# A change to a kernel

A Trainium2 kernel in raw Bass. Each change is traced through the code before it is run; then its result is given, and at the end why.

## The inputs

From the reference program:

~~~python
D_MODEL = 1024
BATCH = 1
SEQ = 1024
DEPTH = 1
DEC_BATCH = 8
DEC_SEQ = 4
PAST_LEN = 8192
PAGE_SIZE = 128
D_A = D_MODEL // 2
H_A = 4
DK = D_A // H_A
DV = D_A // H_A
D_B = D_MODEL - D_A
POOL_WINDOWS = (2, 4, 8, 16)
POOL_GROUP = D_B // len(POOL_WINDOWS)
POOL_HIST = max(POOL_WINDOWS) - 1
D_MIX = D_A + D_B
D_IN = 4 * D_A + D_B
CHUNK = 64
N_EXPERTS = 32
TOP_K = 4
D_FF = 1024
SWIGLU_LIMIT = 7.0
SWIGLU_ALPHA = 1.702
EPS = 1e-6
kernel_name = "hymba_hgrn2_pool_moe_adaln_step"
_drawn_inputs = setup_inputs
def setup_inputs(seed: int = 0) -> dict:
    key = jax.random.key(seed)
    ks = jax.random.split(key, 24)
    f32 = jnp.float32
    nrm = lambda k, shp, s: jax.random.normal(k, shp, f32) * s
    return {
        "x_prompt": nrm(ks[0], (BATCH, SEQ, D_MODEL), 1.0),
        "x_sample": nrm(ks[1], (DEC_BATCH, DEC_SEQ, D_MODEL), 1.0),
        "state_hgrn": nrm(ks[2], (DEPTH, DEC_BATCH, H_A, DK, DV), 0.5),
        "state_pool": nrm(ks[3], (DEPTH, DEC_BATCH, POOL_HIST, D_B), 1.0),
        "c_prompt": nrm(ks[4], (BATCH, D_MODEL), 1.0),
        "c_sample": nrm(ks[5], (DEC_BATCH, D_MODEL), 1.0),
        "w_ada": nrm(ks[6], (DEPTH, D_MODEL, 6 * D_MODEL), 0.5 * D_MODEL ** -0.5),
        "b_ada": nrm(ks[7], (DEPTH, 6 * D_MODEL), 0.02),
        "norm1": 1.0 + nrm(ks[8], (DEPTH, D_MODEL), 0.02),
        "norm2": 1.0 + nrm(ks[9], (DEPTH, D_MODEL), 0.02),
        "w_in": nrm(ks[10], (DEPTH, D_MODEL, D_IN), D_MODEL ** -0.5),
        "lower_bounds": nrm(ks[11], (DEPTH + 1, D_A), 0.5),
        "hgrn_norm": 1.0 + nrm(ks[12], (DEPTH, H_A, DV), 0.02),
        "w_pool": nrm(ks[13], (DEPTH, len(POOL_WINDOWS), POOL_GROUP, POOL_GROUP), POOL_GROUP ** -0.5),
        "pool_scale": 1.0 + nrm(ks[14], (DEPTH, D_B), 0.1),
        "w_out": nrm(ks[15], (DEPTH, D_MIX, D_MODEL), D_MIX ** -0.5),
        "w_router": nrm(ks[16], (DEPTH, D_MODEL, N_EXPERTS), D_MODEL ** -0.5),
        "b_router": nrm(ks[17], (DEPTH, N_EXPERTS), 0.01),
        "w_gu": nrm(ks[18], (DEPTH, N_EXPERTS, D_MODEL, 2 * D_FF), D_MODEL ** -0.5),
        "b_gu": nrm(ks[19], (DEPTH, N_EXPERTS, 2 * D_FF), 0.02),
        "w_down": nrm(ks[20], (DEPTH, N_EXPERTS, D_FF, D_MODEL), D_FF ** -0.5),
        "b_down": nrm(ks[21], (DEPTH, N_EXPERTS, D_MODEL), 0.02),
        "final_norm": 1.0 + nrm(ks[22], (D_MODEL,), 0.02),
    }
def setup_inputs(seed=0):
    import zlib
    import numpy as np
    out = dict(_drawn_inputs(seed))
    spreads = {}
    factors = {'norm1': 3.156,
     'norm2': 3.0,
     'hgrn_norm': 5.531,
     'b_router': 20.056,
     'b_gu': 8.0,
     'b_down': 42.403,
     'final_norm': 7.897}
    for name, (base, spread) in spreads.items():
        noise = np.random.default_rng([zlib.crc32(name.encode()), seed]).standard_normal(out[name].shape)
        drawn = base * np.exp(spread * noise) if base else spread * noise
        out[name] = __import__('jax').numpy.asarray(drawn.astype(out[name].dtype))
    for name, factor in factors.items():
        out[name] = (out[name] * factor).astype(out[name].dtype)
    return out
~~~

## The kernel

This version passes the check below. Parts that the changes do not touch are left out, as marked.

~~~python
from contextlib import ExitStack
import concourse.bass as bass
from concourse import mybir
F32 = mybir.dt.float32
F32R = mybir.dt.float32r
I32 = mybir.dt.int32
U32 = mybir.dt.uint32
ALU = mybir.AluOpType
ACT = mybir.ActivationFunctionType
AX = mybir.AxisListType.X
P = 128
D = 1024
KT = D // P
H = 4
HW = H * P
D_IN = 4 * HW + HW
WINDOWS = (2, 4, 8, 16)
HIST = max(WINDOWS) - 1
NTOK = 1024
NB, TS = 8, 4
NS = NB * TS
TILES = NTOK // P
NT = NTOK + NS
NC = 1 + NB
MODS = 6
SH1, SC1, G1, SH2, SC2, G2 = range(MODS)
E = 32
TOPK = 4
FF = 1024
FT = FF // P
LIMIT = 7.0
ALPHA = 1.702
EPS = 1e-6
ITEM = 256
REGION = -(-NT // ITEM) * ITEM
SLOTS = E * REGION
ITEMS = E + NT * TOPK // ITEM
SIZES = (128, 144, 160, 176, 192, 224, 256)
IDLE = len(SIZES)
BLOCKS = (1, 2, 4, 8, 16, 32, 64)
BLOCKS_S = (1, 2)
class Signals(dict):
    def __init__(self, nc, phase):
        super().__init__()
        self.nc, self.phase = nc, phase
    def __missing__(self, name):
        self[name] = self.nc.alloc_semaphore(f"{self.phase}_{name}")
        return self[name]
    def clear(self):
        self.nc.clear_and_free_semaphores(list(self.values()))
        self.nc.all_engine_barrier()
def modulation(nc, a, scratch):
    NP = MODS * D // 512
    BUF = 3
    s = Signals(nc, "ada")
    with ExitStack() as ctx:
        def sb(name, shape, dt=F32):
            return ctx.enter_context(nc.sbuf_tensor(name, shape, dt))
# ... lines 59 to 66 left out
        pt = ctx.enter_context(nc.psum_tensor("pt", [P, 512], F32))
        pm = [ctx.enter_context(nc.psum_tensor(f"pm{j}", [P, 512], F32)) for j in range(BUF)]
# ... lines 69 to 71 left out
        def _(sp):
            sp.dma_start(c9[0:1, :], a["c_prompt"]).then_inc(s["c_in"], 16)
            sp.dma_start(c9[1:NC, :], a["c_sample"]).then_inc(s["c_in"], 16)
            with sp.Fori(0, NP // BUF) as i:
                for j in range(BUF):
                    sp.wait_ge(s[f"w_free{j}"], i + 1)
                    sp.wait_ge(s[f"mod_free{j}"], i + 1)
                    cols = bass.ds((i * BUF + j) * 512, 512)
                    sp.dma_start(wada[j][:, :, :], w_view[:, :, cols]).then_inc(s[f"w_in{j}"], 16)
                    sp.dma_start(bada[j][:, :], a["b_ada"][0:1, cols].broadcast_to([NC, 512])).then_inc(s[f"b_in{j}"], 16)
        @block.gpsimd
        def _(pool):
            pool.memset(ident[:, :], 0.0).then_inc(s["ident0"], 1)
            pool.wait_ge(s["ident0"], 1)
            pool.affine_select(out=ident[:, :], in_=ident[:, :], compare_op=ALU.not_equal, fill=1.0,
                               base=0, pattern=[[-1, P]], channel_multiplier=1).then_inc(s["ident"], 1)
            pool.memset(blank[:, :, 0], 0)
            pool.iota(blank[:, :, 1], [[1, SLOTS // P]], base=NT * TOPK, channel_multiplier=SLOTS // P).then_inc(s["blank"], 1)
            pool.wait_ge(s["blank"], 1)
            pool.dma_start(scratch["slots"].rearrange("(p n) c -> p n c", p=P), blank[:, :, :]).then_inc(s["list_out"], 16)
            pool.wait_ge(s["list_out"], 16)
# ... lines 93 to 111 left out
        def _(act):
            act.wait_ge(s["c_in"], 32)
            act.activation(sig[:, :], c9[:, :], ACT.Sigmoid).then_inc(s["c_sig"], 1)
            with act.Fori(0, NP // BUF) as i:
                for j in range(BUF):
                    act.wait_ge(s[f"mod{j}"], i + 1)
                    act.dma_start(scratch["mod"][:, bass.ds((i * BUF + j) * 512, 512)], modt[j][:, :]).then_inc(s[f"mod_out{j}"], 16)
            for j in range(BUF):
                act.wait_ge(s[f"mod_out{j}"], 16 * (NP // BUF) + 16)
# ... lines 121 to 137 left out
def mixing(nc, a, scratch, out, keep):
    s = Signals(nc, "mix")
    with ExitStack() as ctx:
        def sb(name, shape, dt=F32):
            return ctx.enter_context(nc.sbuf_tensor(name, shape, dt))
# ... lines 143 to 146 left out
        w_pool = sb("w_pool", [P, H, P])
# ... lines 148 to 171 left out
        f, q, k, lf, b, eb, qb, kend, dk = (sb(n, [P, HW]) for n in ("f", "q", "k", "lf", "b", "eb", "qb", "kend", "dk"))
        sgf, sgq = f, q
        v, gs = sb("v", [P, HW]), sb("gs", [P, HW])
        lev = [sb(f"lev{i}", [P, HW]) for i in range(2)]
        A = sb("A", [P, HW])
        S = sb("S", [P, HW])
# ... lines 178 to 181 left out
        pw1 = sb("pw1", [P, 5 * P])
# ... lines 183 to 206 left out
        pA, pB, pQ, pF, pV, pI, pG, pW = (ctx.enter_context(nc.psum_tensor(n, [P, 512], F32))
                                          for n in ("pA", "pB", "pQ", "pF", "pV", "pI", "pG", "pW"))
        flat_in = w_in[:, :, :].rearrange("p k n -> p (k n)")
        NBH = NB * H
# ... lines 211 to 223 left out
        def _(sp):
# ... lines 225 to 232 left out
            for j in range(5):
                sp.dma_start(w_in[:, :, j * HW:(j + 1) * HW],
                             a["w_in"][0].rearrange("(k p) n -> p k n", p=P)[:, :, j * HW:(j + 1) * HW]).then_inc(s["w_in"], 16)
            sp.dma_start(w_out[:, :, :], a["w_out"][0].rearrange("(k p) n -> p k n", p=P)).then_inc(s["w_in"], 16)
            sp.dma_start(w_pool[:, :, :], a["w_pool"][0].rearrange("g c d -> c g d")).then_inc(s["w_in"], 16)
            sp.dma_start(w_rt[:, :, :], a["w_router"][0].rearrange("(k p) n -> p k n", p=P)).then_inc(s["w_in"], 16)
            with sp.Fori(0, TILES) as t:
                sp.wait_ge(s["x_free"], t + 1)
                sp.dma_start(x[:, :], a["x_prompt"][0, bass.ds(t * P, P), :]).then_inc(s["x_in"], 16)
                sp.wait_ge(s["x1"], t + 1)
                sp.dma_start(scratch["x1"][bass.ds(t * P, P), :], x[:, :]).then_inc(s["x1_out"], 16)
                sp.wait_ge(s["h2"], t + 1)
                sp.dma_start(scratch["h2"][bass.ds(t * P, P), :], h[:, :]).then_inc(s["h2_out"], 16)
            sp.wait_ge(s["S"], TILES + 1)
            sp.dma_start(out["S_p"][0, 0].rearrange("h k v -> k h v"), S[:, :].rearrange("p (h v) -> p h v", h=H)).then_inc(s["st_out"], 16)
            sp.wait_ge(s["x_free"], TILES + 1)
            sp.wait_ge(s["h2_out"], 16 * (TILES + 1))
            sp.dma_start(x[0:NS, :], a["norm1"].broadcast_to([NS, D])).then_inc(s["rows_s"], 16)
            sp.dma_start(h[0:NS, :], a["norm2"].broadcast_to([NS, D])).then_inc(s["rows_s"], 16)
            for dst, m in adds:
                for j in range(NB):
                    sp.dma_start(dst[j * TS:(j + 1) * TS, :], mod[1 + j:2 + j, m * D:(m + 1) * D].broadcast_to([TS, D])).then_inc(s["rows_s"], 16)
            sp.wait_ge(s["rows_s_set"], 1)
            sp.dma_start(x[0:NS, :], a["x_sample"].rearrange("b t d -> (b t) d")).then_inc(s["x_in"], 16)
            sp.wait_ge(s["g_mm"], TILES + 1)
            sp.dma_start(S0, a["state_hgrn"][0].rearrange("b h k v -> k b h v")).then_inc(s["s0_in"], 16)
            sp.dma_start(hist, a["state_pool"][0].rearrange("b r c -> (b r) c")).then_inc(s["hist_in"], 16)
            sp.dma_start(out["H_s"][0, :, 0:HIST - TS, :], a["state_pool"][0, :, TS:HIST, :]).then_inc(s["st_out"], 16)
            sp.wait_ge(s["x1"], TILES + 1)
            sp.dma_start(scratch["x1"][NTOK:NT, :], x[0:NS, :]).then_inc(s["x1_out"], 16)
            sp.wait_ge(s["h2"], TILES + 1)
            sp.dma_start(scratch["h2"][NTOK:NT, :], h[0:NS, :]).then_inc(s["h2_out"], 16)
            sp.wait_ge(s["S_s"], NBH)
# ... lines 266 to 268 left out
            sp.wait_ge(s["tab_out"], 16)
            sp.wait_ge(s["st_out"], 16 * 3)
            sp.wait_ge(s["x1_out"], 16 * (TILES + 1))
            sp.wait_ge(s["h2_out"], 16 * (TILES + 2))
        def pe_tile(pe, t, T, G, blocks, sample):
            done = t + 1
            pe.wait_ge(s["h1"], done)
            for kt in range(KT):
                bank = (pA, pB)[kt // 4]
                last = pe.transpose(bank[:, (kt % 4) * T:(kt % 4 + 1) * T], h[0:T, kt * P:(kt + 1) * P], ident[0:T, 0:T])
            last.then_inc(s["hT_ps"], 1)
            pe.wait_ge(s["hT_lo"], done)
            pe.wait_ge(s["hT_hi"], done)
# ... lines 282 to 316 left out
                                     xl[:, m * T:(m + 1) * T], start=True, stop=True)
                last.then_inc(s["lvl_mm"], 1)
            pe.wait_ge(s["kend"], done)
            for m in range(H):
                last = pe.transpose(pW[0:T, m * P:(m + 1) * P], kend[:, m * T:(m + 1) * T], ident[:, :])
            last.then_inc(s["kT_ps"], 1)
            pe.wait_ge(s["pool_d"], done)
            for m in range(H):
                last = pe.matmul(pV[:, m * T:(m + 1) * T], w_pool[:, m, :], pw1[:, m * T:(m + 1) * T], start=True, stop=True)
            last.then_inc(s["pool_mm"], 1)
            pe.wait_ge(s["v"], done)
            pe.wait_ge(s["qb"], done)
            pe.wait_ge(s["lvl"], base + len(blocks) + 1)
            if not sample:
                pe.wait_ge(s["S"], done)
                for m in range(H):
# ... lines 333 to 335 left out
                pe.wait_ge(s["kT"], done)
                pe.wait_ge(s["gs"], done)
                for m in range(H):
                    last = pe.matmul(pG[:, m * P:(m + 1) * P], kT[0:T, m * P:(m + 1) * P], v[0:T, m * P:(m + 1) * P], start=True, stop=True)
                last.then_inc(s["S_mm"], 1)
            else:
# ... lines 342 to 350 left out
                pe.wait_ge(s["Vz"], 1)
                pe.wait_ge(s["gs"], done)
                for j in range(NB):
                    bank = (pG, pF)[j % 2]
                    if j >= 2:
                        pe.wait_ge(s["S_s"], H * (j - 1))
                    for m in range(H):
                        last = pe.matmul(bank[:, m * P:(m + 1) * P], kT[0:T, m * P:(m + 1) * P], Vz[:, j, m * P:(m + 1) * P], start=True, stop=True)
                    last.then_inc(s["S_s_mm"], 1)
            pe.wait_ge(s["o"], done)
            for m in range(H):
                last = pe.transpose(pA[:, m * T:(m + 1) * T], o[0:T, m * P:(m + 1) * P], ident[0:T, 0:T])
            last.then_inc(s["oT_ps"], 1)
            pe.wait_ge(s["oT"], done)
            pe.wait_ge(s["pool_y"], done)
            for n, bank in enumerate((pW, pQ)):
# ... lines 367 to 371 left out
            for kt in range(KT):
                bank = (pA, pB)[kt // 4]
                last = pe.transpose(bank[:, (kt % 4) * T:(kt % 4 + 1) * T], h[0:T, kt * P:(kt + 1) * P], ident[0:T, 0:T])
            last.then_inc(s["h2T_ps"], 1)
            pe.wait_ge(s["h2T_lo"], done)
            pe.wait_ge(s["h2T_hi"], done)
# ... lines 378 to 381 left out
            pe.matmul(pV[0:T, 0:E], tri[0:T, 0:T], chosen[0:T, :], start=True, stop=True)
            pe.matmul(pV[:, E:2 * E], ones[0:T, :], chosen[0:T, :], start=True, stop=True).then_inc(s["rank_mm"], 1)
        LV = len(BLOCKS) + 1
        @block.tensor
        def _(pe):
# ... lines 387 to 391 left out
            with pe.Fori(0, TILES) as t:
                pe_tile(pe, t, P, P, BLOCKS, False)
            pe.wait_ge(s["rank_used"], TILES)
            for m in range(H):
                last = pe.transpose(pB[:, m * P:(m + 1) * P], vx[:, m, HIST:HIST + P], ident[:, :])
# ... lines 397 to 399 left out
        def act_norm(act, src, T, col, done, tag):
            act.activation(junk[0:T, :], src, ACT.Square,
                           accum_out=ss[0:T, col:col + 1]).then_inc(s["ss" + tag], 1)
            act.wait_ge(s["ss" + tag], done)
            act.activation(rs[0:T, col:col + 1], ss[0:T, col:col + 1], ACT.Ln, scale=1.0 / D, bias=eps[0:T, :]).then_inc(s["ln" + tag], 1)
            act.wait_ge(s["ln" + tag], done)
            act.activation(rs[0:T, col:col + 1], rs[0:T, col:col + 1], ACT.Exp, scale=-0.5).then_inc(s["r" + tag], 1)
        def act_tile(act, t, T, G, blocks, sample):
            done = t + 1
            n = H * T
            act.wait_ge(s["x_in"], 16 * done if isinstance(t, int) else t * 16 + 16)
            act_norm(act, x[0:T, :], T, 0, done, "1")
            act.wait_ge(s["hT_ps"], done)
            act.activation(hT[:, 0:4 * T], pA[:, 0:4 * T], ACT.Copy).then_inc(s["hT_lo"], 1)
            act.wait_ge(s["f_mm"], done)
            act.activation(sgf[:, 0:n], pF[:, 0:n], ACT.Sigmoid).then_inc(s["sgf"], 1)
            act.wait_ge(s["q_mm"], done)
            act.activation(sgq[:, 0:n], pQ[:, 0:n], ACT.Sigmoid).then_inc(s["sgq"], 1)
            act.wait_ge(s["v_mm"], done)
            if not sample:
                act.wait_ge(s["carried"], done)
                act.activation(vx[:, :, HIST:HIST + T], pV[:, 0:n].rearrange("p (h t) -> p h t", h=H), ACT.Copy).then_inc(s["vx"], 1)
            act.wait_ge(s["i_mm"], done)
            act.activation(v[0:T, :], pI[0:T, :], ACT.Copy).then_inc(s["v"], 1)
            act.wait_ge(s["g_mm"], done)
            act.activation(gs[0:T, :], pG[0:T, :], ACT.Sigmoid).then_inc(s["sgg"], 1)
            if sample:
                act.activation(vtc, pV[:, 0:n], ACT.Copy).then_inc(s["vtc"], 1)
                act.activation(vxs[:, :, :, HIST:HIST + TS], pV[:, 0:n].rearrange("p (h b t) -> p h b t", h=H, b=NB), ACT.Copy)
                act.wait_ge(s["hist_ps"], 1)
                act.activation(vxs[:, :, :, 0:HIST], pB[:, 0:H * NB * HIST].rearrange("p (h b t) -> p h b t", h=H, b=NB), ACT.Copy).then_inc(s["vx"], 1)
                act.wait_ge(s["vrow_s_ps"], 1)
                act.activation(junk[0:NS, 0:HW], pA[0:NS, :], ACT.Copy).then_inc(s["vrow_s"], 1)
                act.wait_ge(s["vrow_s"], 1)
                for j in range(NB):
                    act.dma_start(out["H_s"][0, j, HIST - TS:HIST, :], junk[j * TS:(j + 1) * TS, 0:HW]).then_inc(s["vrow_out"], 16)
                act.wait_ge(s["vrow_out"], 16 + 16 * NB)
            act.wait_ge(s["f"], done)
            act.activation(lf[:, 0:n], f[:, 0:n], ACT.Ln).then_inc(s["lf"], 1)
            act.wait_ge(s["b"], done)
            act.activation(eb[:, 0:n], b[:, 0:n], ACT.Exp).then_inc(s["eb"], 1)
            act.wait_ge(s["dk"], done)
            act.activation(dk[:, 0:n], dk[:, 0:n], ACT.Exp).then_inc(s["ek"], 1)
            level = t * (LV - 1)
            for i in range(len(blocks)):
                act.wait_ge(s["dlev"], level + i + 1)
                act.activation(lev[i % 2][:, 0:n], lev[i % 2][:, 0:n], ACT.Exp).then_inc(s["elev"], 1)
            act.wait_ge(s["kT_ps"], done)
            act.activation(kT[0:T, :], pW[0:T, :], ACT.Copy).then_inc(s["kT"], 1)
            act.wait_ge(s["o_mm"], done)
            for m in range(H):
                last = act.activation(junk[0:T, m * P:(m + 1) * P], pI[0:T, m * P:(m + 1) * P], ACT.Square,
                                      accum_out=ss[0:T, 2 + m:3 + m])
            last.then_inc(s["sso"], 1)
            act.wait_ge(s["sso"], done)
            act.activation(rs[0:T, 2:2 + H], ss[0:T, 2:2 + H], ACT.Ln, scale=1.0 / P, bias=eps[0:T, :]).then_inc(s["lno"], 1)
            act.wait_ge(s["lno"], done)
            act.activation(rs[0:T, 2:2 + H], rs[0:T, 2:2 + H], ACT.Exp, scale=-0.5).then_inc(s["ro"], 1)
            act.wait_ge(s["oT_ps"], done)
            act.activation(mixT[:, 0:n], pA[:, 0:n], ACT.Copy).then_inc(s["oT"], 1)
            act.wait_ge(s["x1"], done)
            act_norm(act, x[0:T, :], T, 1, done, "2")
            act.wait_ge(s["h2T_ps"], done)
            act.activation(hT[:, 0:4 * T], pA[:, 0:4 * T], ACT.Copy).then_inc(s["h2T_lo"], 1)
            act.wait_ge(s["nmax"], done)
            act.activation(sm[0:T, 1:5], top[0:T, 0:TOPK], ACT.Exp, bias=sm[0:T, 0:1], accum_out=sm[0:T, 5:6]).then_inc(s["etop"], 1)
        @block.scalar
        def _(act):
            act.wait_ge(s["lbd"], 1)
            act.activation(lb[:, :], lbd[:, :], ACT.Sigmoid).then_inc(s["lb"], 1)
            act.wait_ge(s["consts"], 1)
            with act.Fori(0, TILES) as t:
                act_tile(act, t, P, P, BLOCKS, False)
            act.wait_ge(s["vrow_ps"], 1)
            act.activation(junk[:, 0:HW], pB[:, :], ACT.Copy).then_inc(s["vrow"], 1)
            act.wait_ge(s["vrow"], 1)
            act.dma_start(out["H_p"][0, 0], junk[P - HIST:P, 0:HW]).then_inc(s["vrow_out"], 16)
            act.wait_ge(s["vrow_out"], 16)
            act_tile(act, TILES, NS, TS, BLOCKS_S, True)
        def halves(ap, B):
            w = ap.rearrange("p (j two c) -> p j two c", two=2, c=B)
            return w[:, :, 0, :], w[:, :, 1, :], w[:, :, 0, B - 1:B]
        def dve_tile(dve, t, T, G, blocks, sample):
            done = t + 1
            n = H * T
            dve.wait_ge(s["r1"], done)
            if not sample:
                dve.wait_ge(s["h2_out"], t * 16 + 16)
            dve.scalar_tensor_tensor(out=h[0:T, :], in0=x[0:T, :], scalar=rs[0:T, 0:1], in1=mul1[0:T, :], op0=ALU.mult, op1=ALU.mult).then_inc(s["h0"], 1)
            dve.wait_ge(s["h0"], done)
            dve.tensor_tensor(h[0:T, :], h[0:T, :], add1[0:T, :], ALU.add).then_inc(s["h1"], 1)
            dve.wait_ge(s["hT_ps"], done)
# ... lines 492 to 497 left out
            dve.tensor_tensor(q[:, 0:n], sgq[:, 0:n], pQ[:, 0:n], ALU.mult).then_inc(s["q"], 1)
            dve.wait_ge(s["lf"], done)
            rmask = reset_s if sample else reset
            dve.tensor_tensor_scan(b[:, 0:n], rmask[:, 0:n], lf[:, 0:n], 0.0, ALU.mult, ALU.add).then_inc(s["b"], 1)
            dve.wait_ge(s["b"], done)
            bg = b[:, 0:n].rearrange("p (g c) -> p g c", c=G)
            dve.tensor_tensor(dk[:, 0:n].rearrange("p (g c) -> p g c", c=G), bg[:, :, G - 1:G].broadcast_to([P, n // G, G]), bg, ALU.subtract).then_inc(s["dk"], 1)
            dve.wait_ge(s["sgg"], done)
            dve.tensor_tensor(gs[0:T, :], gs[0:T, :], pG[0:T, :], ALU.mult).then_inc(s["gs"], 1)
            base = t * LV
            def take(i):
                dve.wait_ge(s["lvl_mm"], base + i + 1)
                if i:
                    dve.wait_ge(s["lvl"], base + i)
                dve.sem_inc(s["met"], 1)
                mask = ident if i == 0 else masks[i - 1]
                dve.copy_predicated(A[0:T, 0:n].rearrange("p (h t) -> p h t", h=H),
                                    mask[0:T, 0:T].bitcast(I32).unsqueeze(1).broadcast_to([T, H, T]),
                                    (pQ if i == 0 else lvl_ps[i % 2])[0:T, 0:n].rearrange("p (h t) -> p h t", h=H)).then_inc(s["lvl"], 1)
# ... lines 517 to 524 left out
                    take(0)
                if i >= 2:
                    take(i - 1)
            take(len(blocks) - 1)
            take(len(blocks))
            if not sample:
                dve.wait_ge(s["S_mm"], done)
                for m in range(H):
                    last = dve.scalar_tensor_tensor(out=S[:, m * P:(m + 1) * P], in0=S[:, m * P:(m + 1) * P], scalar=eb[:, (m + 1) * T - 1:(m + 1) * T],
                                                    in1=pG[:, m * P:(m + 1) * P], op0=ALU.mult, op1=ALU.add)
                last.then_inc(s["S"], 1)
            dve.wait_ge(s["ro"], done)
            dve.wait_ge(s["gn"], done)
# ... lines 538 to 540 left out
            last.then_inc(s["o"], 1)
            dve.wait_ge(s["pool_mm"], done)
            for m in range(H):
                last = dve.tensor_scalar(mixT[:, n + m * T:n + (m + 1) * T], pV[:, m * T:(m + 1) * T], cols[:, 2 * H + m:2 * H + m + 1], None, ALU.mult)
# ... lines 545 to 562 left out
            dve.tensor_tensor(h[0:T, :], h[0:T, :], add2[0:T, :], ALU.add).then_inc(s["h2"], 1)
            dve.wait_ge(s["h2T_ps"], done)
            dve.tensor_copy(hT[:, 4 * T:8 * T], pB[:, 0:4 * T]).then_inc(s["h2T_hi"], 1)
            dve.wait_ge(s["router_mm"], done)
            dve.tensor_tensor(lg[0:T, :], pI[0:T, 0:E], b_rt[0:T, :], ALU.add).then_inc(s["lg"], 1)
            dve.wait_ge(s["lg"], done)
            dve.sem_inc(s["met"], 1)
# ... lines 570 to 594 left out
            dve.wait_ge(s["pd_kept"], done)
            dve.tensor_tensor(pos[0:T, :], pV[0:T, 0:E], slot0[0:T, :], ALU.add).then_inc(s["pos"], 1)
            dve.wait_ge(s["pos"], done)
            dve.tensor_tensor(hot[0:T, :].rearrange("p (c e) -> p c e", c=TOPK), hot[0:T, :].rearrange("p (c e) -> p c e", c=TOPK),
                              pos[0:T, :].unsqueeze(1).broadcast_to([T, TOPK, E]), ALU.mult).then_inc(s["hotpos"], 1)
            dve.tensor_tensor(slot0[:, :], slot0[:, :], pV[:, E:2 * E], ALU.add).then_inc(s["rank_used"], 1)
            dve.wait_ge(s["hotpos"], done)
            dve.tensor_reduce(slotf[0:T, :], hot[0:T, :].rearrange("p (c e) -> p c e", c=TOPK), AX, ALU.add).then_inc(s["slotf"], 1)
# ... lines 603 to 608 left out
        def _(dve):
# ... lines 610 to 623 left out
            dve.scalar_tensor_tensor(out=mul1[:, :], in0=mul1[:, :], scalar=1.0, in1=x[:, :], op0=ALU.add, op1=ALU.mult)
            dve.scalar_tensor_tensor(out=mul2[:, :], in0=mul2[:, :], scalar=1.0, in1=h[:, :], op0=ALU.add, op1=ALU.mult).then_inc(s["x_free"], 1)
            dve.wait_ge(s["x_free"], 1)
            dve.wait_ge(s["consts"], 1)
            with dve.Fori(0, TILES) as t:
                dve_tile(dve, t, P, P, BLOCKS, False)
                dve.wait_ge(s["x1_out"], t * 16 + 16)
                dve.sem_inc(s["x_free"], 1)
            dve.wait_ge(s["rows_s"], 16 * (2 + 5 * NB))
            dve.scalar_tensor_tensor(out=mul1[0:NS, :], in0=mul1[0:NS, :], scalar=1.0, in1=x[0:NS, :], op0=ALU.add, op1=ALU.mult)
            dve.scalar_tensor_tensor(out=mul2[0:NS, :], in0=mul2[0:NS, :], scalar=1.0, in1=h[0:NS, :], op0=ALU.add, op1=ALU.mult).then_inc(s["rows_s_set"], 1)
            dve.wait_ge(s["rows_s_set"], 1)
            dve.memset(A[0:NS, 0:H * NS], 0.0)
            dve_tile(dve, TILES, NS, TS, BLOCKS_S, True)
            M = ITEMS + 1
            dve.wait_ge(s["rank_used"], TILES + 1)
            cnt = pos
            dve.wait_ge(s["slotc"], TILES + 1)
            dve.tensor_tensor(cnt[:, :], slot0[:, :], region0[:, :], ALU.subtract).then_inc(s["im0"], 1)
            dve.wait_ge(s["im0"], 1)
# ... lines 644 to 685 left out
            dve.tensor_scalar(tab_f[:, 2:3], ic[0:M, 6:7], float(SLOTS - ITEM), None, ALU.min).then_inc(s["items"], 1)
        def pool_tile(pool, t, T, G, blocks, sample):
            done = t + 1
            n = H * T
            pool.wait_ge(s["f"], done)
            pool.sem_inc(s["met"], 1)
            pool.tensor_scalar(k[:, 0:n], f[:, 0:n], -1.0, 1.0, ALU.mult, ALU.add).then_inc(s["k"], 1)
            pool.wait_ge(s["q"], done)
            pool.wait_ge(s["eb"], done)
            pool.tensor_tensor(qb[:, 0:n], q[:, 0:n], eb[:, 0:n], ALU.mult).then_inc(s["qb"], 1)
            pool.wait_ge(s["ek"], done)
            pool.wait_ge(s["k"], done)
            pool.tensor_tensor(kend[:, 0:n], k[:, 0:n], dk[:, 0:n], ALU.mult).then_inc(s["kend"], 1)
            level = t * (LV - 1)
            for i, B in enumerate(blocks):
# ... lines 701 to 727 left out
            pool.tensor_tensor(pw1[:, 0:n].rearrange("p (h b t) -> p h b t", h=H, b=nb), wd[:, 0:n].rearrange("p (h b t) -> p h b t", h=H, b=nb),
                               src[:, :, :, HIST:HIST + tt], ALU.subtract).then_inc(s["pool_d"], 1)
            if not sample:
                pool.wait_ge(s["pool_d"], done)
                pool.sem_inc(s["met"], 1)
                for g, w in enumerate(WINDOWS):
                    last = pool.memset(icnt[:, g, :], 1.0 / w)
                last.then_inc(s["icnt"], 1)
                pool.wait_ge(s["icnt"], done)
            pool.wait_ge(s["gs"], done)
            pool.tensor_tensor(gs[0:T, :], gs[0:T, :], hnorm[0:T, :], ALU.mult).then_inc(s["gn"], 1)
            if sample:
                pool.wait_ge(s["g_mm"], done)
                pool.memset(Qz, 0.0).then_inc(s["Qz0"], 1)
                pool.wait_ge(s["Qz0"], 1)
# ... lines 743 to 752 left out
            pool.sem_inc(s["met"], 1)
# ... lines 754 to 759 left out
        def _(pool):
# ... lines 761 to 816 left out
            pool_tile(pool, TILES, NS, TS, BLOCKS_S, True)
            pool.wait_ge(s["listed"], 64 * (TILES + 1))
    s.clear()
def experts(nc, a, scratch):
    s = Signals(nc, "moe")
    UNITS, GU = FT + 4, FT
    PIECES, RAW = UNITS // 2, 3
    SPLIT, AHEAD, BANKS = 4, 3, 3
    FIRST = 0
    with ExitStack() as ctx:
        def sb(name, shape, dt=F32):
            return ctx.enter_context(nc.sbuf_tensor(name, shape, dt))
        def ps(name):
            return ctx.enter_context(nc.psum_tensor(name, [P, 512], F32))
# ... lines 831 to 852 left out
        def field(eng, i, c, top):
            return eng.value_load(table[0:1, bass.ds(i * 3 + c, 1)], min_val=0, max_val=top)
# ... lines 855 to 857 left out
                def choose(low, high):
                    if high - low == 1:
                        body(i, SIZES[low])
                        return
                    mid = (low + high) // 2
                    with eng.If(cls < mid):
                        choose(low, mid)
                    with eng.Else():
                        choose(mid, high)
                with eng.If(cls < IDLE):
                    choose(0, len(SIZES))
        def raw_unit(k):
            piece = raw[k // 2 % RAW]
            if k < GU:
                return piece[:, :, :, k % 2 * P:(k % 2 + 1) * P]
            return piece[:, k % 2, :, :].rearrange("p k (u n) -> p u k n", u=2)
# ... lines 874 to 877 left out
            def load(e, q):
                for u in range(2):
                    src = (gu_view[bass.ds(e, 1), u, :, :, q * 256:(q + 1) * 256] if q < GU // 2
                           else dn_view[bass.ds(e, 1), 2 * q - GU + u])
                    sp.dma_start(raw[q % RAW][:, u, :, :], src.rearrange("o p k n -> (o p) k n")).then_inc(s[f"raw{q % RAW}"], 16)
            def load_bias(e):
                sp.dma_start(brow[:, :], bgu_view[bass.ds(e, 1)].rearrange("o j p -> (o j) p")).then_inc(s["brow"], 16)
            def load_slots(item):
                first = field(sp, item, 2, SLOTS - ITEM)
                for m in range(2):
                    sp.dma_start(idx[:, m, :], scratch["slots"][bass.ds(first + m * P, P), :]).then_inc(s["idx"], 16)
# ... lines 889 to 910 left out
                        sp.sem_inc(s["met"], 1)
# ... lines 912 to 917 left out
            def gather(item, m):
                pool.wait_ge(s["idx"], item * 32 + 32)
                pool.sem_inc(s["met"], 1)
                pool.indirect_dma_start(xg[m][:, :], None, scratch["h2"][:, :],
                                        bass.IndirectOffsetOnAxis(ap=idx[:, m, 0:1], axis=0)).then_inc(s["xg"], 16)
# ... lines 923 to 927 left out
                        pool.sem_inc(s["met"], 1)
# ... lines 929 to 939 left out
                        pool.sem_inc(s["met"], 1)
# ... lines 941 to 946 left out
                pool.sem_inc(s["met"], 1)
# ... lines 948 to 954 left out
                    pool.sem_inc(s["met"], 1)
# ... lines 956 to 963 left out
            def transpose_rows(item, g):
                m, half = g // 2, g % 2
                if g == 0:
                    pe.wait_ge(s["xg"], item * 32 + 32)
                    if item is not FIRST:
                        pe.wait_ge(s["y0"], 2 * item - 1)
                        pe.wait_ge(s["y1"], 2 * item - 1)
                elif g > 1:
                    pe.wait_ge(s["xlo"], item * 4 + g - 1)
                for c in range(4):
                    last = pe.transpose(pt[half][:, c * P:(c + 1) * P], xg[m][:, (half * 4 + c) * P:(half * 4 + c + 1) * P], identm[:, :])
                last.then_inc(s["x_ps"], 1)
            def transpose_bias(item):
                pe.wait_ge(s["brow"], item * 16 + 16)
                pe.wait_ge(s["xlo"], item * 4 + 3)
                pe.sem_inc(s["met"], 1)
                pe.transpose(pt[0][:, 0:2 * FT], brow[:, :], identm[0:2 * FT, 0:2 * FT]).then_inc(s["bcol_ps"], 1)
            def product(k, u, kt, moving, n):
                bank, wh, wl = pz[k % BANKS][u], hi[k % SPLIT][:, u, kt, :], lo[k % SPLIT][:, u, kt, :]
                both = lambda: pe.matmul(bank[:, :, 0:n], wh, moving[:, kt, :, 0:n], start=(kt == 0), stop=(kt == KT - 1))
                if kt == 0:
                    both()
                last = pe.matmul(bank[:, 0, 0:n], wl, moving[:, kt, 0, 0:n], start=False, stop=False)
                return both() if kt else last
            def transpose_y(i, n, half):
                pe.wait_ge(s["read"], i * UNITS + GU + 2 * half + 2 + BANKS)
                pe.wait_ge(s["y0"], 2 * i + 2) if half else pe.wait_ge(s["bcol"], i + 2)
                pe.wait_ge(s["y1"], 2 * i + 2) if half else pe.wait_ge(s["xlo"], i * 4 + 8)
                for m, rows in enumerate((min(P, n), n - P)):
                    if rows > 0:
                        for c in range(4):
                            bank, at = (pt[m], c * P) if n > P else (pt[c // 2], c % 2 * P)
                            last = pe.transpose(bank[0:rows, at:at + P], yT[:, half * 4 + c, m * P:m * P + rows], identm[:, :])
                last.then_inc(s["y_ps"], 1)
# ... lines 998 to 1033 left out
        def _(act):
            def split_hi(i, k):
                kk = k % UNITS
                q = kk // 2
                act.wait_ge(s[f"raw{q % RAW}"], (i + k // UNITS) * 64 + q // RAW * 32 + 32)
                if k >= AHEAD:
                    act.wait_ge(s["unit_mm"], i * UNITS + k - AHEAD + 1)
                act.activation(hi[kk % SPLIT][:, :, :, :], raw_unit(kk), ACT.Copy).then_inc(s["hi"], 1)
            def rows_hi(item, g):
                m, half = g // 2, g % 2
                act.wait_ge(s["x_ps"], item * 4 + g + 1)
                act.activation(xs[:, half * 4:half * 4 + 4, 0, m * P:(m + 1) * P], pt[half][:, :].rearrange("p (k t) -> p k t", k=4), ACT.Copy).then_inc(s["xhi"], 1)
            def act_hi(i, n, j):
                act.wait_ge(s["act"], i * GU + j + 1)
                act.activation(acts[:, j, 0, 0:n], act1[j % 2][:, 0:n], ACT.Copy).then_inc(s["ahi"], 1)
            def y_out(i, n, half):
                act.wait_ge(s["y_ps"], 2 * i + half + 1)
                if half == 0:
                    act.wait_ge(s["y_free"], i + 1)
                w = 512 if n > P else 256
                act.activation(y[0][0:min(P, n), half * 512:half * 512 + w], pt[0][0:min(P, n), 0:w], ACT.Copy).then_inc(s["y0"], 1)
            def item(i, n):
                for k in range(UNITS):
# ... lines 1057 to 1076 left out
                    if k < GU:
                        act.wait_ge(s["gate"], i * GU + k + 1)
                        act.activation(sig[c][:, 0:n], gate[c][:, 0:n], ACT.Sigmoid, scale=ALPHA).then_inc(s["sig"], 1)
                    if k == GU - 1:
                        split_hi(i, k + AHEAD)
# ... lines 1082 to 1094 left out
            def split_lo(i, k):
                kk = k % UNITS
                dve.wait_ge(s["hi"], i * UNITS + k + 1)
                dve.tensor_tensor(lo[kk % SPLIT][:, :, :, :], raw_unit(kk), hi[kk % SPLIT][:, :, :, :].bitcast(F32), ALU.subtract).then_inc(s["lo"], 1)
            def rows_lo(item, g):
                m, half = g // 2, g % 2
                dve.wait_ge(s["xhi"], item * 4 + g + 1)
                def part(h):
                    return xs[:, half * 4:half * 4 + 4, h, m * P:(m + 1) * P]
                dve.tensor_tensor(part(1), pt[half][:, :].rearrange("p (k t) -> p k t", k=4), part(0).bitcast(F32), ALU.subtract).then_inc(s["xlo"], 1)
            def bias_cols(item):
                dve.wait_ge(s["bcol_ps"], item + 1)
                dve.tensor_copy(bcol[:, :], pt[0][:, 0:2 * FT]).then_inc(s["bcol"], 1)
                dve.wait_ge(s["bcol"], item + 1)
            def finish(i, n, j):
                dve.wait_ge(s["clip"], i * GU + j + 1)
                dve.wait_ge(s["glu"], i * GU + j + 1)
                dve.wait_ge(s["alo"], i * GU + j + 1)
                dve.scalar_tensor_tensor(out=act1[j % 2][:, 0:n], in0=up[j % 2][:, 0:n], scalar=1.0, in1=glu[j % 2][:, 0:n],
                                         op0=ALU.add, op1=ALU.mult).then_inc(s["act"], 1)
            def y_out(i, n, half):
                dve.wait_ge(s["y_ps"], 2 * i + half + 1)
                if half == 0:
                    dve.wait_ge(s["y_free"], i + 1)
                if n > P:
                    dve.tensor_copy(y[1][0:n - P, half * 512:(half + 1) * 512], pt[1][0:n - P, :]).then_inc(s["y1"], 1)
                else:
                    dve.tensor_copy(y[0][0:n, half * 512 + 256:(half + 1) * 512], pt[1][0:n, 0:256]).then_inc(s["y1"], 1)
# ... lines 1123 to 1159 left out
def combination(nc, a, scratch, out, keep):
    with ExitStack() as ctx:
        def sb(name, shape, dt=F32):
            return ctx.enter_context(nc.sbuf_tensor(name, shape, dt))
        def two(name, shape, dt=F32):
            return [sb(f"{name}{j}", shape, dt) for j in range(2)]
# ... lines 1166 to 1174 left out
        ppT = [ctx.enter_context(nc.psum_tensor(f"ppT{j}", [P, 512], F32)) for j in range(2)]
        pb = [[ctx.enter_context(nc.psum_tensor(f"pb{j}{c}", [P, 512], F32)) for c in range(2)] for j in range(2)]
        block = ctx.enter_context(nc.Block())
        PAIRS = TILES // 2
        def all_tiles(eng, body, T_last=NS):
            with eng.Fori(0, PAIRS) as i:
                for u in range(2):
                    body(i, u, P, i * 2 + u, False)
            body(PAIRS, 0, T_last, TILES, True)
        def pick(ap, t, T):
            return ap[0:T, t:t + 1, :] if isinstance(t, int) else ap[0:T, bass.ds(t, 1), :]
        @block.sync
        def _(sp):
# ... lines 1188 to 1191 left out
            sp.dma_start(bdown[:, :], a["b_down"][0]).then_inc(s["rows"], 16)
            def tile(i, u, T, t, sample):
                sp.wait_ge(s[f"sum{u}"], i + 1)
                rows = scratch["y"].rearrange("(t c) d -> t (c d)", c=TOPK)
                sp.dma_start(yk[u][0:T, :, :].rearrange("p c d -> p (c d)"), rows[NTOK:NT, :] if sample else rows[bass.ds(t * P, P), :]).then_inc(s[f"yk{u}"], 16)
                src = scratch["x1"][NTOK:NT, :] if sample else scratch["x1"][bass.ds(t * P, P), :]
                sp.dma_start(x1[u][0:T, :], src).then_inc(s[f"x1{u}"], 16)
            all_tiles(sp, tile)
        @block.gpsimd
        def _(pool):
            for u in range(2):
                pool.sem_inc(s[f"sum{u}"], 1)
            def tile(i, u, T, t, sample):
                g = gate2_s if sample else gate2
                pool.wait_ge(s["rows"], 16 * (NB + 3))
                pool.wait_ge(s[f"weighed{u}"], i + 1)
                pool.tensor_tensor(acc[u][0:T, :], acc[u][0:T, :], g[0:T, :], ALU.mult).then_inc(s[f"gated{u}"], 1)
                pool.wait_ge(s[f"gated{u}"], i + 1)
                pool.wait_ge(s[f"x1{u}"], i * 16 + 16)
                pool.tensor_tensor(acc[u][0:T, :], acc[u][0:T, :], x1[u][0:T, :], ALU.add).then_inc(s[f"sum{u}"], 1)
            all_tiles(pool, tile)
        @block.tensor
        def _(pe):
            pe.wait_ge(s["rows"], 16 * (NB + 3))
            def tile(i, u, T, t, sample):
                pe.wait_ge(s[f"picked{u}"], i + 1)
                pe.transpose(ppT[u][0:E, 0:T], pd[u][0:T, :], ident[0:T, 0:T]).then_inc(s[f"pT_ps{u}"], 1)
                pe.wait_ge(s[f"pT{u}"], i + 1)
                for c in range(2):
                    last = pe.matmul(pb[u][c][0:T, :], pT[u][:, 0:T], bdown[:, c * 512:(c + 1) * 512], start=True, stop=True)
                last.then_inc(s[f"bias{u}"], 1)
            all_tiles(pe, tile)
        @block.scalar
        def _(act):
            for u in range(2):
                act.sem_inc(s[f"out{u}"], 16)
            def tile(i, u, T, t, sample):
                act.wait_ge(s[f"pT_ps{u}"], i + 1)
                act.activation(pT[u][:, 0:T], ppT[u][0:E, 0:T], ACT.Copy).then_inc(s[f"pT{u}"], 1)
# ... lines 1231 to 1233 left out
                act.wait_ge(s[f"ss{u}"], i + 1)
                act.activation(r[u][0:T, :], ss[u][0:T, :], ACT.Ln, scale=1.0 / D, bias=eps[0:T, :]).then_inc(s[f"ln{u}"], 1)
                act.wait_ge(s[f"ln{u}"], i + 1)
                act.activation(r[u][0:T, :], r[u][0:T, :], ACT.Exp, scale=-0.5).then_inc(s[f"r{u}"], 1)
# ... lines 1238 to 1267 left out
def build(nc, a, out):
    def dram(name, shape, dt=F32):
        return nc.dram_tensor(name, shape, dt, kind="Internal").ap()
# ... lines 1271 to 1278 left out
    with ExitStack() as ctx:
        keep = {
            "probs": ctx.enter_context(nc.sbuf_tensor("probs", [P, TILES + 1, TOPK], F32)),
            "pdense": ctx.enter_context(nc.sbuf_tensor("pdense", [P, TILES + 1, E], F32)),
            "ident": ctx.enter_context(nc.sbuf_tensor("ident", [P, P], F32)),
# ... lines 1284 to 1288 left out
OUTPUTS = {
# ... lines 1290 to 1292 left out
def kernel(**inputs):
# ... lines 1294 to 1298 left out
    for name, value in inputs.items():
        arrays["in_" + name] = np.ascontiguousarray(value)
        a[name] = nc.dram_tensor("in_" + name, arrays["in_" + name].shape, F32, kind="ExternalInput").ap()
    out = {name: nc.dram_tensor("out_" + name, shape, F32, kind="ExternalOutput").ap() for name, shape in OUTPUTS.items()}
# ... lines 1303 to 1306 left out
~~~

## The check

Each version is built for the chip and then run in the instruction-level simulator with its race detector on. The run must end, and the outputs must be finite and agree with the reference within bounds. A version can fail by a data race, a semaphore race, a deadlock, NaN or inf, wrong values, a read of memory that it has not written, or a refusal by the build. The simulator fills memory that was never written with NaN and refuses most reads of bytes that still belong to an earlier tile.

## Change 1, to the kernel above

~~~diff
--- before.py
+++ after.py
@@ -236,17 +236,19 @@
             sp.dma_start(w_out[:, :, :], a["w_out"][0].rearrange("(k p) n -> p k n", p=P)).then_inc(s["w_in"], 16)
             sp.dma_start(w_pool[:, :, :], a["w_pool"][0].rearrange("g c d -> c g d")).then_inc(s["w_in"], 16)
             sp.dma_start(w_rt[:, :, :], a["w_router"][0].rearrange("(k p) n -> p k n", p=P)).then_inc(s["w_in"], 16)
+            sp.wait_ge(s["x_free"], 1)
             with sp.Fori(0, TILES) as t:
-                sp.wait_ge(s["x_free"], t + 1)
                 sp.dma_start(x[:, :], a["x_prompt"][0, bass.ds(t * P, P), :]).then_inc(s["x_in"], 16)
                 sp.wait_ge(s["x1"], t + 1)
                 sp.dma_start(scratch["x1"][bass.ds(t * P, P), :], x[:, :]).then_inc(s["x1_out"], 16)
                 sp.wait_ge(s["h2"], t + 1)
                 sp.dma_start(scratch["h2"][bass.ds(t * P, P), :], h[:, :]).then_inc(s["h2_out"], 16)
+                sp.wait_ge(s["x1_out"], t * 16 + 16)
+                sp.sem_inc(s["met"], 1)
             sp.wait_ge(s["S"], TILES + 1)
             sp.dma_start(out["S_p"][0, 0].rearrange("h k v -> k h v"), S[:, :].rearrange("p (h v) -> p h v", h=H)).then_inc(s["st_out"], 16)
-            sp.wait_ge(s["x_free"], TILES + 1)
             sp.wait_ge(s["h2_out"], 16 * (TILES + 1))
+            sp.wait_ge(s["h2T_ps"], TILES)
             sp.dma_start(x[0:NS, :], a["norm1"].broadcast_to([NS, D])).then_inc(s["rows_s"], 16)
             sp.dma_start(h[0:NS, :], a["norm2"].broadcast_to([NS, D])).then_inc(s["rows_s"], 16)
             for dst, m in adds:
@@ -272,6 +274,11 @@
             sp.wait_ge(s["h2_out"], 16 * (TILES + 2))
         def pe_tile(pe, t, T, G, blocks, sample):
             done = t + 1
+            def pooling():
+                pe.wait_ge(s["pool_d"], done)
+                for m in range(H):
+                    last = pe.matmul(pV[:, m * T:(m + 1) * T], w_pool[:, m, :], pw1[:, m * T:(m + 1) * T], start=True, stop=True)
+                last.then_inc(s["pool_mm"], 1)
             pe.wait_ge(s["h1"], done)
             for kt in range(KT):
                 bank = (pA, pB)[kt // 4]
@@ -320,10 +327,8 @@
             for m in range(H):
                 last = pe.transpose(pW[0:T, m * P:(m + 1) * P], kend[:, m * T:(m + 1) * T], ident[:, :])
             last.then_inc(s["kT_ps"], 1)
-            pe.wait_ge(s["pool_d"], done)
-            for m in range(H):
-                last = pe.matmul(pV[:, m * T:(m + 1) * T], w_pool[:, m, :], pw1[:, m * T:(m + 1) * T], start=True, stop=True)
-            last.then_inc(s["pool_mm"], 1)
+            if sample:
+                pooling()
             pe.wait_ge(s["v"], done)
             pe.wait_ge(s["qb"], done)
             pe.wait_ge(s["lvl"], base + len(blocks) + 1)
@@ -357,6 +362,8 @@
                     for m in range(H):
                         last = pe.matmul(bank[:, m * P:(m + 1) * P], kT[0:T, m * P:(m + 1) * P], Vz[:, j, m * P:(m + 1) * P], start=True, stop=True)
                     last.then_inc(s["S_s_mm"], 1)
+            if not sample:
+                pooling()
             pe.wait_ge(s["o"], done)
             for m in range(H):
                 last = pe.transpose(pA[:, m * T:(m + 1) * T], o[0:T, m * P:(m + 1) * P], ident[0:T, 0:T])
@@ -407,6 +414,16 @@
         def act_tile(act, t, T, G, blocks, sample):
             done = t + 1
             n = H * T
+            def decays():
+                act.wait_ge(s["f"], done)
+                act.activation(lf[:, 0:n], f[:, 0:n], ACT.Ln).then_inc(s["lf"], 1)
+                act.wait_ge(s["b"], done)
+                act.activation(eb[:, 0:n], b[:, 0:n], ACT.Exp).then_inc(s["eb"], 1)
+                act.wait_ge(s["dk"], done)
+                act.activation(dk[:, 0:n], dk[:, 0:n], ACT.Exp).then_inc(s["ek"], 1)
+            def gates():
+                act.wait_ge(s["g_mm"], done)
+                act.activation(gs[0:T, :], pG[0:T, :], ACT.Sigmoid).then_inc(s["sgg"], 1)
             act.wait_ge(s["x_in"], 16 * done if isinstance(t, int) else t * 16 + 16)
             act_norm(act, x[0:T, :], T, 0, done, "1")
             act.wait_ge(s["hT_ps"], done)
@@ -415,15 +432,16 @@
             act.activation(sgf[:, 0:n], pF[:, 0:n], ACT.Sigmoid).then_inc(s["sgf"], 1)
             act.wait_ge(s["q_mm"], done)
             act.activation(sgq[:, 0:n], pQ[:, 0:n], ACT.Sigmoid).then_inc(s["sgq"], 1)
+            if not sample:
+                decays()
             act.wait_ge(s["v_mm"], done)
             if not sample:
                 act.wait_ge(s["carried"], done)
                 act.activation(vx[:, :, HIST:HIST + T], pV[:, 0:n].rearrange("p (h t) -> p h t", h=H), ACT.Copy).then_inc(s["vx"], 1)
             act.wait_ge(s["i_mm"], done)
             act.activation(v[0:T, :], pI[0:T, :], ACT.Copy).then_inc(s["v"], 1)
-            act.wait_ge(s["g_mm"], done)
-            act.activation(gs[0:T, :], pG[0:T, :], ACT.Sigmoid).then_inc(s["sgg"], 1)
             if sample:
+                gates()
                 act.activation(vtc, pV[:, 0:n], ACT.Copy).then_inc(s["vtc"], 1)
                 act.activation(vxs[:, :, :, HIST:HIST + TS], pV[:, 0:n].rearrange("p (h b t) -> p h b t", h=H, b=NB), ACT.Copy)
                 act.wait_ge(s["hist_ps"], 1)
@@ -434,18 +452,16 @@
                 for j in range(NB):
                     act.dma_start(out["H_s"][0, j, HIST - TS:HIST, :], junk[j * TS:(j + 1) * TS, 0:HW]).then_inc(s["vrow_out"], 16)
                 act.wait_ge(s["vrow_out"], 16 + 16 * NB)
-            act.wait_ge(s["f"], done)
-            act.activation(lf[:, 0:n], f[:, 0:n], ACT.Ln).then_inc(s["lf"], 1)
-            act.wait_ge(s["b"], done)
-            act.activation(eb[:, 0:n], b[:, 0:n], ACT.Exp).then_inc(s["eb"], 1)
-            act.wait_ge(s["dk"], done)
-            act.activation(dk[:, 0:n], dk[:, 0:n], ACT.Exp).then_inc(s["ek"], 1)
+            if sample:
+                decays()
             level = t * (LV - 1)
             for i in range(len(blocks)):
                 act.wait_ge(s["dlev"], level + i + 1)
                 act.activation(lev[i % 2][:, 0:n], lev[i % 2][:, 0:n], ACT.Exp).then_inc(s["elev"], 1)
             act.wait_ge(s["kT_ps"], done)
             act.activation(kT[0:T, :], pW[0:T, :], ACT.Copy).then_inc(s["kT"], 1)
+            if not sample:
+                gates()
             act.wait_ge(s["o_mm"], done)
             for m in range(H):
                 last = act.activation(junk[0:T, m * P:(m + 1) * P], pI[0:T, m * P:(m + 1) * P], ACT.Square,
@@ -482,6 +498,9 @@
         def dve_tile(dve, t, T, G, blocks, sample):
             done = t + 1
             n = H * T
+            def gates():
+                dve.wait_ge(s["sgg"], done)
+                dve.tensor_tensor(gs[0:T, :], gs[0:T, :], pG[0:T, :], ALU.mult).then_inc(s["gs"], 1)
             dve.wait_ge(s["r1"], done)
             if not sample:
                 dve.wait_ge(s["h2_out"], t * 16 + 16)
@@ -502,8 +521,8 @@
             dve.wait_ge(s["b"], done)
             bg = b[:, 0:n].rearrange("p (g c) -> p g c", c=G)
             dve.tensor_tensor(dk[:, 0:n].rearrange("p (g c) -> p g c", c=G), bg[:, :, G - 1:G].broadcast_to([P, n // G, G]), bg, ALU.subtract).then_inc(s["dk"], 1)
-            dve.wait_ge(s["sgg"], done)
-            dve.tensor_tensor(gs[0:T, :], gs[0:T, :], pG[0:T, :], ALU.mult).then_inc(s["gs"], 1)
+            if sample:
+                gates()
             base = t * LV
             def take(i):
                 dve.wait_ge(s["lvl_mm"], base + i + 1)
@@ -528,6 +547,7 @@
             take(len(blocks) - 1)
             take(len(blocks))
             if not sample:
+                gates()
                 dve.wait_ge(s["S_mm"], done)
                 for m in range(H):
                     last = dve.scalar_tensor_tensor(out=S[:, m * P:(m + 1) * P], in0=S[:, m * P:(m + 1) * P], scalar=eb[:, (m + 1) * T - 1:(m + 1) * T],
@@ -627,8 +647,6 @@
             dve.wait_ge(s["consts"], 1)
             with dve.Fori(0, TILES) as t:
                 dve_tile(dve, t, P, P, BLOCKS, False)
-                dve.wait_ge(s["x1_out"], t * 16 + 16)
-                dve.sem_inc(s["x_free"], 1)
             dve.wait_ge(s["rows_s"], 16 * (2 + 5 * NB))
             dve.scalar_tensor_tensor(out=mul1[0:NS, :], in0=mul1[0:NS, :], scalar=1.0, in1=x[0:NS, :], op0=ALU.add, op1=ALU.mult)
             dve.scalar_tensor_tensor(out=mul2[0:NS, :], in0=mul2[0:NS, :], scalar=1.0, in1=h[0:NS, :], op0=ALU.add, op1=ALU.mult).then_inc(s["rows_s_set"], 1)
~~~

### Trace

1. The diff, hunk by hunk.
 - sync, tile loop: `x_free` is awaited once, at 1, before the loop. Each trip ends with `wait_ge(s["x1_out"], t * 16 + 16)` and a `met` increment.
 - sync, after the loop: the `x_free` wait for TILES + 1 goes; a wait on `h2T_ps` for TILES is added.
 - PE: `pooling()` (reads `w_pool` and `pw1`, writes pV, increments `pool_mm`) moves, for prompt tiles, from before the `v` wait to after `S_mm`.
 - ACT: `decays()` (`lf`, `eb`, `dk`) moves earlier for prompt tiles, after `sgq`; `gates()` (pG to `gs`, `sgg`) moves after `kT`. The sample order stays.
 - DVE: the `gs` product moves after the last `take` for prompt tiles.
 - DVE loop: the `x1_out` wait and the `x_free` increment go.

2. Counts in the sync loop. DVE's set-up `scalar_tensor_tensor` increments `x_free` to 1, then waits for 1, so the sync wait for 1 is met. Trip 0 stores x1, giving `x1_out` 16, and its closing wait asks 16. Trip 3 asks 64 after four stores, trip 7 asks 128 after eight. The sample store adds the ninth, matching the final `16 * (TILES + 1)` = 144. `x_in` is likewise 16 per tile, and ACT asks t*16+16. No count is off.

3. Can the load of tile t+1 overwrite `x` while tile t still reads it? The next load follows `wait_ge(s["h2"], t + 1)` and the full x1 store count. The `h2` increment sits on the in-place add of `add2` to `h`. The normalisation that feeds it is left out, but `h2` is the normalised x1, and ACT's square of `x` comes before `r2`. The store as a reader is closed by `x1_out`; each store is alone on that semaphore when awaited, so 16 more means all the data landed. The Trainium skill's DMA page warns against an intermediate value or two in-flight transfers sharing one semaphore, and neither occurs here.

4. Could ACT now start tile t+1 too far ahead of DVE's tail of tile t? ACT still ends tile t with the `nmax` wait and the `etop` activation. Its new early work writes `junk`, `ss` column 0 and `rs` column 0. `rs` column 0 was last read by DVE before `h0`, well before `h2`. ACT's `hT` write waits for `hT_ps`; PE reaches that only after `h1` of tile t+1, which DVE issues after its waits on `h2T_ps` and `router_mm` of tile t. So hT, the banks and the level buffers of tile t+1 are still behind tile t. DVE's rewrite of `h` keeps its `h2_out` wait: 16 at t=0, 64 at t=3, 128 at t=7, with the final 16*(TILES+2) showing one initial credit of 16.

5. After the loop, sync overwrites `x[0:NS]`, `h[0:NS]` and the `adds` rows. Readers of `x`: the seventh `h2` and `x1_out` 128 close them by the last trip (t = 7). Readers of `h`: the store, closed by `h2_out` 144, and PE's second transpose, closed by `h2T_ps` 8. DVE's own uses of `h` precede `h2`. The modulation rows feed h1, x1 and h2, all before `h2` of tile 7. The count in step 5 called "seventh" is corrected: it is the eighth `h2`, value 8. `rows_s` stays 16*(2+5*8) = 672.

6. Do ACT's early `decays` lock up? In a prompt tile ACT does sgf, sgq, then waits for `f`. DVE's lines forming `f` are partly left out; the printed tail does `q` and then waits for `lf`. ACT has already issued both sigmoids that DVE needs, so f, lf, b, eb, dk, ek alternate without needing v. PE's v, i and g projections depend on `hT`, not on these. ACT then meets `v_mm`, `i_mm`. `eb` of the previous tile was last read by DVE's S update, before `h1`; `dk` was read by pool's `kend`, which PE awaited, and its bytes were last read, as `kT`, by PE's S product, closed by DVE's `S_mm` wait. Both are free.

7. Does the late gate make a cycle? ACT: levels, `kT_ps`, `kT`, `g_mm`, `sgg`. DVE: `take(len(blocks))`, then `sgg`, `gs`, then `S_mm`. PE posts the last `lvl_mm` and then `kT_ps` without printed need of `gs`; afterwards it waits `v`, `qb`, `lvl`, `S`, `kT`, `gs`. Pool awaits `gs` only after `pool_d` and `icnt`. For t=0: `kT_ps` 1, `sgg` 1, `gs` 1, then S_mm 1. The chain runs one way. PE lines 282 to 316 are left out, so any wait there is unseen.

8. pG now holds the gate projection through the levels. Does anything write it meanwhile? The next printed writer is the S product, right behind `pe.wait_ge(s["gs"], done)`, where the guard of the bank stands. The definition of `lvl_ps` is left out; that guard's position suggests its banks are others. DVE's product waits for `sgg`, so ACT and DVE do not read pG together, which the Trainium skill's PSUM page would count as a collision. The guard closes the S matmul against both.

9. Late pooling: pV was read by ACT into `vx` before `pool_d` could form, since the differences read the `vx` window. PE then writes pV, and DVE reads it after `pool_mm`, now between `S_mm` and the `o` wait on PE. DVE's order S, ro, gn, o, `pool_mm` asks nothing that PE withholds: `pooling` needs only `pool_d`. `pw1` is rewritten in tile t+1 after `f`, which lies behind `h1` and so behind DVE's `pool_mm` wait.

10. Did the old `pool_d` wait order anything else? `o_mm` no longer implies `pool_d`. ACT's square into `junk` and DVE's S update follow it, and neither is printed as sharing bytes with the pool windows; the buffers in lines 178 to 206 are partly left out. DVE's write of `o` waits `gn`, which pool issues after `pool_d`. `gs` itself: ACT rewrites it after DVE's `o` of the tile before.

11. Operands are unchanged in engine and memory; the `met` increment on sync only adds to a counter with no printed wait. The riskiest new access is the early reload of `x`, closed by `sp.wait_ge(s["h2"], t + 1)` with the `x1_out` wait; next is pG's longer life, closed by the `gs` wait. No printed line leaves a fault open, so the forecast is that it passes; the residue is the unseen level banks and aliases.

Verdict before the run: it passes the check (chance of passing: 86 in 100).

### Result

The version passed the check.

## Why change 1 passed

A near version failed with a data race:

~~~text
RaceCondition: Single-core race (core 0)
WRITE(h) without proper synchronization with prior op READ(h) which is PE instruction #1768, but this WRITE is only synchronized with PE instructions through #1767. The current op is SDMA packets on HWDGE queue of SP (qSPDynamicHW) engines 0,1,2,3,4,5,6,7,8,9,10,11,12,13,14,15 (#71 on engine 0).
Prior Instruction I-653 :  PE Matmult wait:S[mix_h2]>=R[PE_tmp_397] out=[dt.float32@pA_set:[[512, 128], [1, 128]]] in=[dt.float32@ident_set:[[128, 128], [1, 128]], dt.float32@h_set:[[1024, 128], [1, 128]]] start_tensor_calc=True stop_tensor_calc=True is_transpose=True tile_size=(128, 128) tile_position=(0, 0) 
[cut]
~~~

From that version to this one:

~~~diff
--- before.py
+++ after.py
@@ -249,4 +249,5 @@
             sp.dma_start(out["S_p"][0, 0].rearrange("h k v -> k h v"), S[:, :].rearrange("p (h v) -> p h v", h=H)).then_inc(s["st_out"], 16)
             sp.wait_ge(s["h2_out"], 16 * (TILES + 1))
+            sp.wait_ge(s["h2T_ps"], TILES)
             sp.dma_start(x[0:NS, :], a["norm1"].broadcast_to([NS, D])).then_inc(s["rows_s"], 16)
             sp.dma_start(h[0:NS, :], a["norm2"].broadcast_to([NS, D])).then_inc(s["rows_s"], 16)
@@ -274,4 +275,9 @@
         def pe_tile(pe, t, T, G, blocks, sample):
             done = t + 1
+            def pooling():
+                pe.wait_ge(s["pool_d"], done)
+                for m in range(H):
+                    last = pe.matmul(pV[:, m * T:(m + 1) * T], w_pool[:, m, :], pw1[:, m * T:(m + 1) * T], start=True, stop=True)
+                last.then_inc(s["pool_mm"], 1)
             pe.wait_ge(s["h1"], done)
             for kt in range(KT):
@@ -322,4 +328,6 @@
                 last = pe.transpose(pW[0:T, m * P:(m + 1) * P], kend[:, m * T:(m + 1) * T], ident[:, :])
             last.then_inc(s["kT_ps"], 1)
+            if sample:
+                pooling()
             pe.wait_ge(s["v"], done)
             pe.wait_ge(s["qb"], done)
@@ -355,8 +363,6 @@
                         last = pe.matmul(bank[:, m * P:(m + 1) * P], kT[0:T, m * P:(m + 1) * P], Vz[:, j, m * P:(m + 1) * P], start=True, stop=True)
                     last.then_inc(s["S_s_mm"], 1)
-            pe.wait_ge(s["pool_d"], done)
-            for m in range(H):
-                last = pe.matmul(pV[:, m * T:(m + 1) * T], w_pool[:, m, :], pw1[:, m * T:(m + 1) * T], start=True, stop=True)
-            last.then_inc(s["pool_mm"], 1)
+            if not sample:
+                pooling()
             pe.wait_ge(s["o"], done)
             for m in range(H):
~~~

The easiest place to break is sync's reload of `h` after the prompt loop. The old `sp.wait_ge(s["x_free"], TILES + 1)` protected it: DVE raised `x_free` only after a whole `dve_tile`, which itself waits for `h2T_ps`. The change removes that path. `h2_out` at 144 (one credit of 16 plus eight stores) covers the scratch store of `h`, but not PE, which transposes the same `h` after `h2`.

The new `sp.wait_ge(s["h2T_ps"], TILES)` restores the order. It is raised by the last of the eight transposes, once per tile, so 8 means that the transposes of all eight prompt tiles have read `h`.

The near version lacks that line. Its message names a write of `h` on SP's queue against a PE transpose that waits on `mix_h2`, reads `h` and writes `pA`. That is the second round of transposes; the only printed write of `h` on SP's queue after the prompt loop is the `norm2` load. Rule, from the code and the message: the semaphore of one reader (the store) says nothing about another (PE), unless the engine that issued the first had waited for the other, directly or through another engine.

Inside the loop, `x` is reloaded only after `h2` and the x1 store, and DVE's rewrite of `h` follows its own `h2T_ps` wait. The pooling hunks also differ, but the message does not concern `pV` or `pw1`; their effect alone was not run.

On a chip. No chip run of this version is shown, and a pass in the simulator leaves that open.

The trace in hindsight. The forecast was right. Step 5 decided it: it named PE's second transpose as a reader of `h` and closed it with `h2T_ps` at 8. The slip "seventh" in step 5 is corrected to the eighth within the step. Recounted: `x1_out` 128 after the loop and 144 at the end, `h2_out` 144 and 160 with the credit, `rows_s` 672. Step 11 ranks the reload of `x` as riskiest, while the near version's run failed on `h`, which step 5 had covered. Steps 3, 6, 7, 8 and 10 lean in part on left-out lines: the x1 normalisation, the forming of `f`, PE's projections and level products, the choice of `lvl_ps`, and the window buffers. The pass settles these doubts for the simulator only.

To carry over. When a change removes a wait on a semaphore that an engine raised at the end of a whole tile, list every reader of each buffer overwritten behind it and find a wait for each; here the store of `h` and PE's transposes of `h` needed separate ones.
